# A change to a kernel

A Trainium2 kernel in Tile. Each change is traced through the code before it is run; then its result is given, and at the end why.

## The reference

~~~python
import jax, jax.numpy as jnp
from jax import lax
import numpy as np
D_MODEL = 1024
BATCH = 1
SEQ = 1024
DEPTH = 1
HEAD_DIM = 64
NA_HEADS = 8
NB_HEADS = 8
NB_KV_HEADS = 2
GRID_W = 64
NA_KH_MAX = 8
NA_KW = 16
WIN = 128
BLOCK = 128
ROPE_THETA = 10000.0
D_FF = 2816
EPS = 1e-6
WIDTH_A = NA_HEADS * HEAD_DIM
WIDTH_BQ = NB_HEADS * HEAD_DIM
WIDTH_BKV = NB_KV_HEADS * HEAD_DIM
D_IN = 3 * WIDTH_A + WIDTH_BQ + 2 * WIDTH_BKV + 2 * D_MODEL
SPLITS = (WIDTH_A, 2 * WIDTH_A, 3 * WIDTH_A,
          3 * WIDTH_A + WIDTH_BQ,
          3 * WIDTH_A + WIDTH_BQ + WIDTH_BKV,
          3 * WIDTH_A + WIDTH_BQ + 2 * WIDTH_BKV,
          3 * WIDTH_A + WIDTH_BQ + 2 * WIDTH_BKV + D_MODEL)
kernel_name = "hybrid_natten_swa_gated_macaron"
def rms_norm(x, g):
    xf = x.astype(jnp.float32)
    y = xf * lax.rsqrt(jnp.mean(xf * xf, axis=-1, keepdims=True) + EPS)
    return (y * g.astype(jnp.float32)).astype(x.dtype)
def swiglu(x, w_gate, w_up, w_down):
    return (jax.nn.silu(x @ w_gate) * (x @ w_up)) @ w_down
def rope(x, pos):
    half = x.shape[-1] // 2
    inv = ROPE_THETA ** (-jnp.arange(half, dtype=jnp.float32) / half)
    ang = pos.astype(jnp.float32)[:, None] * inv[None, :]
    cos = jnp.cos(ang)[None, :, None, :]
    sin = jnp.sin(ang)[None, :, None, :]
    x1 = x[..., :half].astype(jnp.float32)
    x2 = x[..., half:].astype(jnp.float32)
    out = jnp.concatenate([x1 * cos - x2 * sin, x2 * cos + x1 * sin], axis=-1)
    return out.astype(x.dtype)
def neighbourhood_attention_2d(q, k, v, rpb):
    B, T, H, dh = q.shape
    rows = T // GRID_W
    kh = min(NA_KH_MAX, rows)
    q = q.reshape(B, rows, GRID_W, H, dh)
    k = k.reshape(B, rows, GRID_W, H, dh)
    v = v.reshape(B, rows, GRID_W, H, dh)
    cols = jnp.arange(GRID_W)
    col_start = jnp.clip(cols - NA_KW // 2, 0, GRID_W - NA_KW)
    col_idx = col_start[:, None] + jnp.arange(NA_KW)[None, :]
    col_off = col_idx - cols[:, None] + (NA_KW - 1)
    rpb = rpb.astype(jnp.float32)
    scale = dh ** -0.5
    def row_block(args):
        r, q_r = args
        rs = jnp.clip(r - kh // 2, 0, rows - kh)
        k_slab = lax.dynamic_slice_in_dim(k, rs, kh, axis=1)
        v_slab = lax.dynamic_slice_in_dim(v, rs, kh, axis=1)
        k_g = k_slab[:, :, col_idx]
        v_g = v_slab[:, :, col_idx]
        row_off = rs + jnp.arange(kh) - r + (NA_KH_MAX - 1)
        bias = rpb[:, row_off[None, :, None], col_off[:, None, :]]
        s = jnp.einsum('bchd,bicjhd->bhcij', q_r, k_g).astype(jnp.float32) * scale
        s = s + bias[None]
        p = jax.nn.softmax(s.reshape(B, H, GRID_W, kh * NA_KW), axis=-1)
        p = p.reshape(B, H, GRID_W, kh, NA_KW).astype(v.dtype)
        return jnp.einsum('bhcij,bicjhd->bchd', p, v_g)
    out = lax.map(row_block, (jnp.arange(rows), jnp.moveaxis(q, 1, 0)))
    return jnp.moveaxis(out, 0, 1).reshape(B, T, H * dh)
def windowed_gqa_sink(q, k, v, sink):
    B, T, Hq, dh = q.shape
    Hkv = k.shape[2]
    G = Hq // Hkv
    nb = T // BLOCK
    qb = q.reshape(B, nb, BLOCK, Hkv, G, dh)
    def band(a):
        ap = jnp.pad(a, ((0, 0), (BLOCK, BLOCK), (0, 0), (0, 0)))
        ab = ap.reshape(B, nb + 2, BLOCK, Hkv, dh)
        return jnp.concatenate([ab[:, :-2], ab[:, 1:-1], ab[:, 2:]], axis=2)
    kb = band(k)
    vb = band(v)
    qpos = jnp.arange(nb)[:, None] * BLOCK + jnp.arange(BLOCK)[None, :]
    kpos = jnp.arange(nb)[:, None] * BLOCK - BLOCK + jnp.arange(3 * BLOCK)[None, :]
    kp = kpos[:, None, :]
    mask = (jnp.abs(qpos[:, :, None] - kp) <= WIN) & (kp >= 0) & (kp < T)
    s = jnp.einsum('bnqhgd,bnkhd->bnhgqk', qb, kb).astype(jnp.float32) * (dh ** -0.5)
    s = jnp.where(mask[None, :, None, None], s, -jnp.inf)
    sink_l = sink.astype(jnp.float32).reshape(Hkv, G)[None, None, :, :, None, None]
    m = jnp.maximum(jnp.max(s, axis=-1, keepdims=True), sink_l)
    e = jnp.exp(s - m)
    p = e / (jnp.sum(e, axis=-1, keepdims=True) + jnp.exp(sink_l - m))
    o = jnp.einsum('bnhgqk,bnkhd->bnqhgd', p.astype(v.dtype), vb)
    return o.reshape(B, T, Hq * dh)
def setup_inputs(seed: int = 0) -> dict:
    key = jax.random.key(seed)
    ks = jax.random.split(key, 20)
    f32 = jnp.float32
    def w(k, shape, fan_in):
        return jax.random.normal(k, shape, f32) * (fan_in ** -0.5)
    def gain(k, shape):
        return 1.0 + 0.02 * jax.random.normal(k, shape, f32)
    return {
        "x": jax.random.normal(ks[0], (BATCH, SEQ, D_MODEL), f32),
        "ffn1_norm": gain(ks[1], (DEPTH, D_MODEL)),
        "ffn1_w_gate": w(ks[2], (DEPTH, D_MODEL, D_FF), D_MODEL),
        "ffn1_w_up": w(ks[3], (DEPTH, D_MODEL, D_FF), D_MODEL),
        "ffn1_w_down": w(ks[4], (DEPTH, D_FF, D_MODEL), D_FF),
        "mix_norm": gain(ks[5], (DEPTH, D_MODEL)),
        "w_in": w(ks[6], (DEPTH, D_MODEL, D_IN), D_MODEL),
        "na_rpb": 0.1 * jax.random.normal(ks[7], (DEPTH, NA_HEADS, 2 * NA_KH_MAX - 1, 2 * NA_KW - 1), f32),
        "sink_logit": 0.5 * jax.random.normal(ks[8], (DEPTH, NB_HEADS), f32),
        "w_branch_a": w(ks[9], (DEPTH, WIDTH_A, D_MODEL), WIDTH_A),
        "w_branch_b": w(ks[10], (DEPTH, WIDTH_BQ, D_MODEL), WIDTH_BQ),
        "w_out": w(ks[11], (DEPTH, D_MODEL, D_MODEL), D_MODEL),
        "ffn2_norm": gain(ks[12], (DEPTH, D_MODEL)),
        "ffn2_w_gate": w(ks[13], (DEPTH, D_MODEL, D_FF), D_MODEL),
        "ffn2_w_up": w(ks[14], (DEPTH, D_MODEL, D_FF), D_MODEL),
        "ffn2_w_down": w(ks[15], (DEPTH, D_FF, D_MODEL), D_FF),
        "final_norm": gain(ks[16], (D_MODEL,)),
    }
def reference(x, ffn1_norm, ffn1_w_gate, ffn1_w_up, ffn1_w_down, mix_norm, w_in, na_rpb,
              sink_logit, w_branch_a, w_branch_b, w_out, ffn2_norm, ffn2_w_gate, ffn2_w_up,
              ffn2_w_down, final_norm):
    B, T, _ = x.shape
    pos = jnp.arange(T)
    h = x
    for l in range(DEPTH):
        h = h + 0.5 * swiglu(rms_norm(h, ffn1_norm[l]), ffn1_w_gate[l], ffn1_w_up[l], ffn1_w_down[l])
        u = rms_norm(h, mix_norm[l])
        z = u @ w_in[l]
        qa, ka, va, qb, kb, vb, ga, gb = jnp.split(z, SPLITS, axis=-1)
        qa = qa.reshape(B, T, NA_HEADS, HEAD_DIM)
        ka = ka.reshape(B, T, NA_HEADS, HEAD_DIM)
        va = va.reshape(B, T, NA_HEADS, HEAD_DIM)
        ya = neighbourhood_attention_2d(qa, ka, va, na_rpb[l])
        qb = rope(qb.reshape(B, T, NB_HEADS, HEAD_DIM), pos)
        kb = rope(kb.reshape(B, T, NB_KV_HEADS, HEAD_DIM), pos)
        vb = vb.reshape(B, T, NB_KV_HEADS, HEAD_DIM)
        yb = windowed_gqa_sink(qb, kb, vb, sink_logit[l])
        merged = jax.nn.sigmoid(ga) * (ya @ w_branch_a[l]) + jax.nn.sigmoid(gb) * (yb @ w_branch_b[l])
        h = h + merged @ w_out[l]
        h = h + 0.5 * swiglu(rms_norm(h, ffn2_norm[l]), ffn2_w_gate[l], ffn2_w_up[l], ffn2_w_down[l])
    return rms_norm(h, final_norm)
_drawn_inputs = setup_inputs
def setup_inputs(seed=0):
    import zlib
    import numpy as np
    out = dict(_drawn_inputs(seed))
    spreads = {}
    factors = {'ffn1_norm': 6.131,
     'mix_norm': 8.0,
     'na_rpb': 7.705,
     'sink_logit': 8.0,
     'ffn2_norm': 7.302,
     'final_norm': 2.86}
    for name, (base, spread) in spreads.items():
        noise = np.random.default_rng([zlib.crc32(name.encode()), seed]).standard_normal(out[name].shape)
        drawn = base * np.exp(spread * noise) if base else spread * noise
        out[name] = __import__('jax').numpy.asarray(drawn.astype(out[name].dtype))
    for name, factor in factors.items():
        out[name] = (out[name] * factor).astype(out[name].dtype)
    return out
~~~

## The kernel

This version passes the check below. Parts that the changes do not touch are left out, as marked.

~~~python
from contextlib import ExitStack
import numpy as np
import concourse.bass as bass
import concourse.tile as tile
from concourse import mybir
from concourse.masks import make_identity
from concourse._compat import with_exitstack
F32 = mybir.dt.float32
F32R = mybir.dt.float32r
AF = mybir.ActivationFunctionType
ALU = mybir.AluOpType
P = 128
T = 1024
D = 1024
NC8 = D // P
NTT = T // P
FF = 2816
NF = FF // P
HD = 64
GW = 64
ROWS = T // GW
NEG = -1.0e30
BIG = 1.0e38
# ... lines 24 to 28 left out
def trunk_kernel(ctx, tc, x, n1, wg1, wu1, wd1, nm, win, rpb, sink, wa, wb, wo,
                 n2, wg2, wu2, wd2, nf, c_rope, c_mask_a, c_mask_b, out):
    nc = tc.nc
    x2 = x.rearrange("b t d -> (b t) d")
    out2 = out.rearrange("b t d -> (b t) d")
    const = ctx.enter_context(tc.tile_pool(name="const", bufs=1))
    main = ctx.enter_context(tc.tile_pool(name="main", bufs=1))
    ps = ctx.enter_context(tc.tile_pool(name="ps", bufs=4, space=bass.MemoryType.PSUM))
    dram = ctx.enter_context(tc.tile_pool(name="dram", bufs=1, space=bass.MemoryType.DRAM))
    uid = [0]
    def nm_(s):
        uid[0] += 1
        return f"{s}_{uid[0]}"
    ident = const.tile([P, P], F32, name="ident")
    make_identity(nc, ident)
# ... lines 44 to 51 stand in the diff
        return main.tile([P, 1024], F32, tag="raw", bufs=4, name=nm_("raw"))
    def xs4():
        return main.tile([P, 1024], F32, tag="xs", bufs=2, name=nm_("xs"))
    def ws4():
        return main.tile([P, 1024], F32R, tag="ws", bufs=8, name=nm_("ws"))
    def split(dst_hi, dst_lo, src, eng=None):
        nc.scalar.copy(dst_hi, src)
        (eng or nc.vector).tensor_tensor(dst_lo, src, f32v(dst_hi), op=ALU.subtract)
    def load_split(h, l, src_ap, a, b):
        n = a * b
        r = raw4()
# ... lines 63 to 65 left out
    def w_cols(w, c0, n=P):
        return w[:, c0:c0 + n].rearrange("(c p) f -> p c f", p=P)
    def load_w(w, c0):
        return load_split(ws4(), ws4(), w_cols(w, c0), w.shape[0] // P, P)
    class Operand:
# ... lines 71 to 74 left out
        def half(self, c, n):
            return self.hi(c)[:, n * 512:(n + 1) * 512], self.lo(c)[:, n * 512:(n + 1) * 512]
        def tile(self, c, t):
            return self.hi(c)[:, t * P:(t + 1) * P], self.lo(c)[:, t * P:(t + 1) * P]
    u = Operand()
    def load_gain(g):
        gb = const.tile([P, 1152], F32, tag="gain", bufs=1, name=nm_("gain"))
        nc.sync.dma_start(gb[:, :D], g.partition_broadcast(P))
        return gb[:, :D]
# ... lines 84 to 86 left out
        nc.scalar.activation(xs, h, AF.Square, accum_out=st[:, 0:1])
# ... lines 88 to 92 left out
    def turned(xs):
        pts = []
        for half in range(2):
            pt = bank("d")
# ... lines 97 to 100 left out
    def to_operand(t, xs):
        for half, pt in enumerate(turned(xs)):
            cs = slice(half * 4, half * 4 + 4)
            ls = slice(8 + half * 4, 12 + half * 4)
            split(ar[:, cs, t * P:(t + 1) * P], ar[:, ls, t * P:(t + 1) * P], pt)
    def mm3(banks, first, last, lhs, rhs, **kw):
        for b, r in zip(banks, rhs):
            nc.tensor.matmul(b, lhs[0], r[0], start=first, stop=False, **kw)
        for b, r in zip(banks, rhs):
            nc.tensor.matmul(b, lhs[0], r[1], start=False, stop=False, **kw)
        for b, r in zip(banks, rhs):
            nc.tensor.matmul(b, lhs[1], r[0], start=False, stop=last, **kw)
    def drain(gen, n=1 << 30):
        for _ in range(n):
# ... lines 115 to 121 stand in the diff
            if t < NTT:
                xs[t] = normed(pre(t), gain)
            if 1 <= t <= NTT:
                turn_tile(t - 1, xs.pop(t - 1))
            if t >= 2:
                post(t - 2)
# ... lines 128 to 131 left out
        return h, l
    def to_strassen(t, xs):
        pa, pb = turned(xs)
        tt = t % 4
        cols = slice(tt * P, (tt + 1) * P)
# ... lines 137 to 152 stand in the diff
        nc.vector.tensor_tensor(t2, pb, t1, op=ALU.subtract)
        nc.vector.tensor_tensor(x11, pb, x12, op=ALU.subtract)
        nc.gpsimd.tensor_tensor(x21, x21, t2, op=ALU.subtract)
        put(T2, t2)
        put(B22, pb)
        put(T1, t1, nc.gpsimd)
# ... lines 159 to 220 stand in the diff
            w = lhs.pop(q)
            h, l = rhs(RIGHT[p])
            if p in ("P1", "P6", "P7", "P4"):
                if p == "P1":
                    bks["W", m] = bank("g")
                b = bks["W", m]
            elif p == "P2":
                b = bks["X", m] = bank("g" if i == 0 else "d")
            else:
                if p == "P5":
                    bks["Y", m] = bank("d")
                b = bks["Y", m]
            for c in range(4):
                cs = slice(c * P, (c + 1) * P)
                mm3([b], c == 0 and p in ("P1", "P2", "P5"), c == 3, (w[:, cs], w[:, 512:][:, cs]),
                    [(h[:, c, :], l[:, c, :])], skip_group_check=True)
                yield
# ... lines 238 to 240 left out
        def after(q):
            i, p, m = seq[q]
            if p in ("P1", "P6"):
                c = snap["11" if p == "P1" else "12", m] = sn()
                nc.scalar.copy(c, bks["W", m])
            elif p == "P5":
                c = snap["22", m] = sn()
                nc.scalar.copy(c, bks["Y", m])
            elif p == "P4":
                if m == 0:
                    snap["21"] = sn()
                    nc.scalar.activation(snap["21"], bks["W", 0], AF.Silu)
                else:
                    emit(i, snap["21"], bks["W", 1], i + NP, 0)
            else:
                key, src = dict(P2=("11", "X"), P7=("22", "W"), P3=("12", "Y"))[p]
                c = snap[key, m]
                nc.vector.tensor_tensor(c, bks[src, m], c, op=ALU.add)
                if m == 0:
# ... lines 260 to 277 stand in the diff
            mm3(bs, i == 0, i == len(hts) - 1, (hh[:, t * P:(t + 1) * P], hl[:, t * P:(t + 1) * P]),
                [(wh[:, n * 512:(n + 1) * 512], wl[:, n * 512:(n + 1) * 512]) for n in range(2)])
        for n in range(2):
            sl = res(t)[:, n * 512:(n + 1) * 512]
            nc.vector.scalar_tensor_tensor(out=sl, in0=bs[n], scalar=scale, in1=sl, op0=ALU.mult, op1=ALU.add)
    def pair_slots(s):
        return ar[:, s, :], ar[:, s + 1, :]
    def load_pair(dst, src):
        r = raw4()
        nc.sync.dma_start(r, src)
        split(dst[0], dst[1], r)
    def down_plan(h_dram, wd):
# ... lines 290 to 292 left out
        for base, n in ((0, 3), (12, 3), (0, 3), (12, 3), (0, 3), (12, 3), (0, 2), (20, 2)):
# ... lines 294 to 296 left out
            for j in range(n):
                f = fs[k + j]
                loads.append(lambda d=hts[j], f=f: load_pair(d, h_dram[f * P:(f + 1) * P, :]))
                loads.append(lambda d=wds[j], f=f: load_pair(d, wd[f * P:(f + 1) * P, :]))
            plan.append((hts, wds, loads))
            k += n
        return plan
    def down_all(plan, src):
        for t in range(NTT):
            nc.sync.dma_start(res(t), src[t * P:(t + 1) * P, :])
        for g in range(len(plan) - 1):
            for t in range(NTT):
                down_tile(t, plan[g][0], plan[g][1], 0.5)
# ... lines 310 to 329 stand in the diff
           for i in range(2)]
    def down1(t):
        down_tile(t, plan[-1][0], plan[-1][1], 0.5)
        nc.gpsimd.dma_start(h_d[t * P:(t + 1) * P, :], res(t))
        return res(t)
    def roped(src, n, t, kc, dst):
# ... lines 336 to 343 stand in the diff
                                       op0=ALU.mult, op1=ALU.mult)
        nc.vector.tensor_tensor(tb[:, :, 32:64], src[:, :, 0:32], sin, op=ALU.mult)
        if n == 8:
            nc.vector.tensor_tensor(dst.rearrange("p (c s d) -> p s c d", c=4, s=2),
                                    ta.rearrange("p (s c) d -> p s c d", s=2),
                                    tb.rearrange("p (s c) d -> p s c d", s=2), op=ALU.add)
        else:
            nc.vector.tensor_tensor(dst.rearrange("p (n d) -> p n d", d=HD), ta, tb, op=ALU.add)
    def stack_q(src, scale, dst):
        for s in range(2):
            a, b = slice(s * HD, s * HD + HD), slice((1 - s) * HD, (1 - s) * HD + HD)
            nc.scalar.activation(dst[s][a], src[a], AF.Copy, scale=scale)
            if scale == 1.0:
                nc.vector.tensor_tensor(dst[s][b], src[a], f32v(dst[s][a]), op=ALU.subtract)
            else:
                nc.vector.scalar_tensor_tensor(out=dst[s][b], in0=src[a], scalar=scale, in1=f32v(dst[s][a]),
                                               op0=ALU.mult, op1=ALU.subtract)
    def stack_k(src, dup, kl, cols):
        for s in range(2):
            a, b = slice(s * HD, s * HD + HD), slice((1 - s) * HD, (1 - s) * HD + HD)
            nc.scalar.copy(dup[s][a, cols], src[a])
# ... lines 365 to 385 stand in the diff
    e_d = dram.tile([8, 8, 31, 24], F32, name="e_d")
    zt = xs4()[:64, :192]
    nc.gpsimd.memset(zt, 0.0)
    e_flat = e_d.rearrange("a h r x -> (a h) r x")
    nc.gpsimd.dma_start(e_flat[:, 0:8, :], zt.rearrange("p (r x) -> p r x", r=8))
# ... lines 391 to 393 left out
    masks = const.tile([P, 1152], F32, tag="gain", bufs=1, name=nm_("masks"))
    mask_a = masks[:, :768].rearrange("p (s k) -> p s k", s=2)
    mask_b = masks[:, 768:]
    nc.sync.dma_start(mask_a, c_mask_a.rearrange("s p k -> p s k"))
    nc.sync.dma_start(mask_b, c_mask_b)
    sk = main.tile([P, 8], F32, name="sk")
    nc.sync.dma_start(sk, sink[0].partition_broadcast(P))
    nsk = main.tile([P, 8], F32, name="nsk")
# ... lines 402 to 404 left out
    def qs_b(t):
        return ar[:, 20 + t, :].rearrange("p (h k) -> p h k", h=8)
    def q_tr(t):
        pt = bank("g")
        for c in range(4):
            nc.tensor.transpose(pt[:, c * P:(c + 1) * P], rotated(t)[:, c * P:(c + 1) * P], ident)
        stack_q(pt.rearrange("p (c t) -> p c t", c=4), 1.0, [qs_b(t)[:, 4 * s:4 * s + 4, :] for s in range(2)])
    for t in range(NTT):
        b = bank("g")
        for c in range(NC8):
            mm3([b], c == 0, c == NC8 - 1, u.tile(c, t), [(wq[c // 2][0][:, c % 2, :], wq[c // 2][1][:, c % 2, :])])
        if t == 0:
            kv_tr(NTT - 1)
        else:
            q_tr(t - 1)
        roped(b.rearrange("p (n d) -> p n d", d=HD), 8, t, 0, rotated(t))
    def perm(a, n):
# ... lines 422 to 428 stand in the diff
            nc.sync.dma_start(braw[r * 8:(r + 1) * 8, :], e_d[:, h, 15 - r:31 - r, :].rearrange("a r x -> a (r x)"))
        for e in range(2):
            nc.vector.tensor_tensor(bias_slot(s)[:, e, :].rearrange("p (d r w) -> p d r w", d=3, r=ROWS),
                                    braw.rearrange("p (r d w) -> p d r w", d=3, w=8),
                                    mask_a[:, e, :].rearrange("p (d r w) -> p d r w", d=3, r=ROWS), op=ALU.add)
# ... lines 434 to 440 stand in the diff
            for c in range(NC8):
                mm3(bs, c == 0, c == NC8 - 1, (w[0][:, c, :], w[1][:, c, :]),
                    [(perm(u.hi(c), n), perm(u.lo(c), n)) for n in range(2)])
                yield
            if base == VA:
                vt = xs4()
                for n in range(2):
                    nc.scalar.copy(vt[:, n * 512:(n + 1) * 512], bs[n])
            elif base == QA:
                for n in range(2):
# ... lines 451 to 457 stand in the diff
                for n in range(2):
                    stack_k(bs[n], kd, kl, slice(n * 512, (n + 1) * 512))
        heads_a[hp] = (qs, kd, kl, va)
    def gate(dc):
        w = load_w(win[0], GA + dc * P)
        bs = [bank("g"), bank("g")]
        for c in range(NC8):
            mm3(bs, c == 0, c == NC8 - 1, (w[0][:, c, :], w[1][:, c, :]), [u.half(c, n) for n in range(2)])
            yield
        gt = xs4()
        for n in range(2):
            nc.scalar.copy(gt[:, n * 512:(n + 1) * 512], bs[n])
        nc.gpsimd.dma_start(g_d[dc * P:(dc + 1) * P, :], gt)
    def filler():
        g = 0
        for ng, hp in ((10, 0), (0, 1), (1, 2), (1, 3), (4, None)):
            for _ in range(ng):
                yield from gate(g)
                g += 1
            if hp is not None:
# ... lines 478 to 629 stand in the diff
        for i in range(2):
            branch(2 * g + i, hts[i])
        return hts
    def load_wo(g):
# ... lines 634 to 638 left out
    for g in range(1, 4):
        cur = out_group(g)
        for t in range(NTT):
            down_tile(t, prev, wds, 1.0)
        prev, wds = cur, load_wo(g)
# ... lines 644 to 657 stand in the diff
        down_tile(t, plan[-1][0], plan[-1][1], 0.5)
        nc.sync.dma_start(out2[t * P:(t + 1) * P, :], normed(res(t), gain))
def _consts():
    half = HD // 2
    inv = np.float32(10000.0) ** (-np.arange(half, dtype=np.float32) / np.float32(half))
    ang = np.arange(T, dtype=np.float32)[:, None] * inv[None, :].astype(np.float32)
    cos = np.cos(ang).astype(np.float32)
    sin = np.sin(ang).astype(np.float32)
    rope = np.stack([cos * np.float32(0.125), sin * np.float32(0.125), cos, sin], axis=1).astype(np.float32)
    r = np.arange(ROWS)
# ... lines 668 to 670 left out
    left = a[None, :] >= a[:, None]
# ... lines 672 to 674 left out
    for cols in ((left, full, right), (full, full, full)):
# ... lines 676 to 681 left out
    mask_b = np.where(np.concatenate([lb, np.ones((P, P), bool), rb], axis=1), 0.0, NEG).astype(np.float32)
# ... lines 683 to 686 left out
def kernel(**inputs):
# ... lines 688 to 693 left out
    for name, v in data.items():
        a = np.ascontiguousarray(v)
        arrays[f"in_{name}_dram"] = a
        args.append(nc.dram_tensor(f"in_{name}_dram", a.shape, mybir.dt.from_np(a.dtype), kind="ExternalInput").ap())
    for i, (shape, dtype) in enumerate(_OUTS):
        dt = mybir.dt.from_np(np.dtype(dtype))
        args.append(nc.dram_tensor(f"out_{i}_dram", shape, dt, kind="ExternalOutput").ap())
# ... lines 701 to 704 left out
~~~

## The check

Each version is built for the chip and then run in the instruction-level simulator with its race detector on. The run must end, and the outputs must be finite and agree with the reference within bounds. A version can fail by a data race, a semaphore race, a deadlock, NaN or inf, wrong values, a read of memory that it has not written, or a refusal by the build. The simulator fills memory that was never written with NaN and refuses most reads of bytes that still belong to an earlier tile. Tile gives a tile its slot at its first write; tiles of one tag take their slots in the order in which the code first writes them, while other ready work may be reordered; a deadlock over slots is found when the kernel is built.

## Change 1, to the kernel above

~~~diff
--- before.py
+++ after.py
@@ -44,8 +44,11 @@
     nhalf = const.tile([P, 1], F32, name="nhalf")
     nc.gpsimd.memset(nhalf, -0.5)
     ar = main.tile([P, 28, 1024], F32R, name="ar")
-    fa = main.tile([P, 8, 1024], F32, name="fa")
-    fa_flat = fa.rearrange("p s k -> p (s k)")
+    fa = main.tile([P, 4096], F32, name="fa")
+    fx = {}
+    def new_fx(k, dt=F32):
+        fx[k] = main.tile([P, 1024], dt, tag=f"fx{k}", bufs=1, name=nm_("fx"))
+        return fx[k]
     def bank(tag):
         return ps.tile([P, 512], F32, tag=tag, name=nm_(tag))
     def raw4():
@@ -115,7 +118,7 @@
             if next(gen, gen) is gen:
                 return
     def res(t):
-        return fa[:, t, :]
+        return fx[t] if t < 4 else fa[:, (t - 4) * 1024:(t - 3) * 1024]
     def transition(pre, gain, turn_tile, post):
         xs = {}
         for t in range(NTT + 2):
@@ -137,16 +140,16 @@
         def put(o, src, eng=None):
             h, l = rhs(o)
             split(h[:, :, cols], l[:, :, cols], src, eng)
-        x11 = fa[:, tt, :512].rearrange("p (c t) -> p c t", c=4)
-        x21 = fa[:, tt, 512:].rearrange("p (c t) -> p c t", c=4)
+        x11 = res(tt)[:, :512].rearrange("p (c t) -> p c t", c=4)
+        x21 = res(tt)[:, 512:].rearrange("p (c t) -> p c t", c=4)
         if t < 4:
             put(B11, pa)
             put(B21, pb)
             nc.scalar.copy(x11, pa)
             nc.scalar.copy(x21, pb)
             return
-        t1 = fa[:, t, :512].rearrange("p (c t) -> p c t", c=4)
-        t2 = fa[:, t, 512:].rearrange("p (c t) -> p c t", c=4)
+        t1 = res(t)[:, :512].rearrange("p (c t) -> p c t", c=4)
+        t2 = res(t)[:, 512:].rearrange("p (c t) -> p c t", c=4)
         x12 = xs4()[:, :512].rearrange("p (c t) -> p c t", c=4)
         nc.scalar.copy(x12, pa)
         nc.vector.tensor_tensor(t1, pa, x11, op=ALU.subtract)
@@ -159,62 +162,49 @@
     def strassen_rest():
         for o, k in ((T3, 0), (T4, 512)):
             h, l = rhs(o)
-            for a in range(2):
-                src = fa[:, 2 * a:2 * a + 2, k:k + 512].rearrange("p t (c k) -> p c t k", c=4)
-                cs = slice(a * 256, (a + 1) * 256)
-                split(h[:, :, cs].rearrange("p c (t k) -> p c t k", t=2), l[:, :, cs].rearrange("p c (t k) -> p c t k", t=2), src)
+            for tt in range(4):
+                cols = slice(tt * P, (tt + 1) * P)
+                split(h[:, :, cols], l[:, :, cols], res(tt)[:, k:k + 512].rearrange("p (c t) -> p c t", c=4))
     NP = NF // 2
-    PRODUCTS = ("P1", "P2", "P6", "P5", "P7", "P3", "P4")
+    PRODUCTS = ("P1", "P2", "P5", "P6", "P7", "P3", "P4")
     RIGHT = dict(P1=B11, P2=B21, P6=T2, P5=T1, P7=T3, P3=B22, P4=T4)
     def hidden(wg, wu, h_dram, at_end):
         seq = [(i, p, m) for i in range(NP) for p in PRODUCTS for m in range(2)]
         ws = (wg, wu)
-        raws, tmps, lhs, snap, bks = {}, {}, {}, {}, {}
+        raws, lhs, snap, bks = {}, {}, {}, {}
         nraw, nsn = [0], [0]
         def raw_slot():
             r = nraw[0] % 6
             nraw[0] += 1
-            return fa[:, 2 + r, :] if r >= 4 else raw4()
+            return res(2 + r) if r >= 4 else raw4()
         def sn():
             order = [8, 9, 10, 11, 0, 1, 2, 3, 4, 5, 6, 7]
             k = order[nsn[0] % 12]
             nsn[0] += 1
-            return fa_flat[:, k * 512:(k + 1) * 512]
+            return res(k // 2)[:, k % 2 * 512:k % 2 * 512 + 512]
+        def load(i, m, half):
+            r = raws[i, m, half] = raw_slot()
+            nc.sync.dma_start(r.rearrange("p (c f) -> p c f", f=P), w_cols(ws[m], (i + half * NP) * P))
         def prep(q):
             if q >= len(seq):
                 return
             i, p, m = seq[q]
-            if p == "P1":
-                rs = []
-                for f in (i, i + NP):
-                    r = raw_slot()
-                    nc.sync.dma_start(r.rearrange("p (c f) -> p c f", f=P), w_cols(ws[m], f * P))
-                    rs.append(r)
-                raws[m] = rs
-            r1, r2 = raws[m]
+            for half in range(2):
+                if (i, m, half) not in raws:
+                    load(i, m, half)
+            r1, r2 = raws[i, m, 0], raws[i, m, 1]
             a11, a12, a21, a22 = r1[:, :512], r1[:, 512:], r2[:, :512], r2[:, 512:]
-            if p == "P1":
-                src = a11
-            elif p == "P2":
-                src = a12
-            elif p == "P6":
-                tmps[m] = xs4()
-                s1, s2 = tmps[m][:, :512], tmps[m][:, 512:]
+            s1 = None
+            if p == "P5":
+                s1 = main.tile([P, 512], F32, tag="s1", bufs=1, name=nm_("s1"))
                 nc.vector.tensor_tensor(s1, a21, a22, op=ALU.add)
-                nc.vector.tensor_tensor(s2, s1, a11, op=ALU.subtract)
-                src = s2
-            elif p == "P5":
-                src = tmps[m][:, :512]
-            elif p == "P7":
+            elif p == "P3":
+                nc.vector.tensor_tensor(a12, a12, a11, op=ALU.subtract)
+            w = ws4()
+            split(w[:, :512], w[:, 512:], dict(P1=a11, P2=a12, P5=s1, P6=a11, P7=a21, P3=a12, P4=a22)[p])
+            if p == "P5":
                 nc.vector.tensor_tensor(a21, a11, a21, op=ALU.subtract)
-                src = a21
-            elif p == "P3":
-                nc.vector.tensor_tensor(a12, a12, tmps[m][:, 512:], op=ALU.subtract)
-                src = a12
-            else:
-                src = a22
-            w = ws4()
-            split(w[:, :512], w[:, 512:], src)
+                nc.vector.tensor_tensor(a11, s1, a11, op=ALU.subtract)
             lhs[q] = w
         def multiply(q):
             i, p, m = seq[q]
@@ -260,18 +250,29 @@
                     nc.scalar.activation(c, c, AF.Silu)
                 else:
                     emit(i, snap[key, 0], c, i + (NP if key == "22" else 0), 0 if key == "11" else 1)
-        AHEAD = 7
-        for q in range(AHEAD):
-            prep(q)
-        yield
-        tailn = 8
-        for q in range(len(seq)):
-            prep(q + AHEAD)
-            yield from multiply(q)
-            after(q)
-            left = len(seq) - 1 - q
-            if left < tailn and at_end:
-                at_end.pop(0)()
+        done = [0]
+        def prep_until(n):
+            while done[0] < min(n, len(seq)):
+                prep(done[0])
+                done[0] += 1
+        def run():
+            for q in range(len(seq)):
+                prep_until(q + 1 if q < 4 else q + 8)
+                yield from multiply(q)
+                after(q)
+                if len(seq) - q <= 8 and at_end:
+                    at_end.pop(0)()
+        return load, prep_until, run()
+    def behind(hid, start):
+        load, prep_until, run = hid
+        def post(t):
+            if t >= 3:
+                drain(run, 4)
+            if t == start:
+                prep_until(4)
+            elif t >= 5:
+                prep_until(2 * t - 4)
+        return post
     def down_tile(t, hts, wds, scale):
         bs = [bank("dg"[t % 2]) for _ in range(2)]
         for i, ((hh, hl), (wh, wl)) in enumerate(zip(hts, wds)):
@@ -310,20 +311,29 @@
                 if plan[g + 1][2]:
                     plan[g + 1][2].pop(0)()
     hid = dram.tile([FF, T], F32, name="hid")
-    gain = load_gain(n1[0])
-    for t in range(NTT):
-        nc.sync.dma_start(res(t), x2[t * P:(t + 1) * P, :])
+    for t in range(4):
+        new_fx(t)
     plan = down_plan(hid, wd1[0])
     hg = hidden(wg1[0], wu1[0], hid, plan[0][2])
-    drain(hg, 1)
-    transition(res, gain, to_strassen, lambda t: drain(hg, 4 if t >= 3 else 0))
+    def load_x(t):
+        nc.sync.dma_start(res(t), x2[t * P:(t + 1) * P, :])
+    load_x(0)
+    gain = load_gain(n1[0])
+    for t in range(1, 4):
+        load_x(t)
+    for m in range(2):
+        hg[0](0, m, 0)
+    for t in range(4, NTT):
+        load_x(t)
+    for m in range(2):
+        hg[0](0, m, 1)
+    transition(res, gain, to_strassen, behind(hg, 2))
     strassen_rest()
-    drain(hg)
+    drain(hg[2])
     down_all(plan, x2)
     h_d = dram.tile([T, D], F32, name="h_d")
     gain = load_gain(nm[0])
-    rope = fa[:, 0, :].rearrange("p (t k d) -> p t k d", t=NTT, k=4)
-    v_b = fa[:, 2, :].rearrange("p (t d) -> p t d", t=NTT)
+    mix = {}
     kd_b = [ar[:, 16, :], ar[:, 17, :]]
     kl_b = ar[:, 18, :]
     wkv = [load_split(ws4(), ws4(), win[0, i * 512:(i + 1) * 512, KVB:KVB + 256].rearrange("(c p) f -> p c f", p=P), 4, 256)
@@ -336,8 +346,8 @@
         tab = xs4()
         ta = tab[:, :n * HD].rearrange("p (n d) -> p n d", d=HD)
         tb = tab[:, 512:512 + n * HD].rearrange("p (n d) -> p n d", d=HD)
-        cos = rope[:, t, kc, :].unsqueeze(1).unsqueeze(1).to_broadcast([P, n, 2, 32])
-        sin = rope[:, t, kc + 1, :].unsqueeze(1).to_broadcast([P, n, 32])
+        cos = mix["rope"][:, t, kc, :].unsqueeze(1).unsqueeze(1).to_broadcast([P, n, 2, 32])
+        sin = mix["rope"][:, t, kc + 1, :].unsqueeze(1).to_broadcast([P, n, 32])
         nc.vector.tensor_tensor(ta.rearrange("p n (h d) -> p n h d", h=2),
                                 src.rearrange("p n (h d) -> p n h d", h=2), cos, op=ALU.mult)
         nc.vector.scalar_tensor_tensor(out=tb[:, :, 0:32], in0=src[:, :, 32:64], scalar=-1.0, in1=sin,
@@ -365,21 +375,30 @@
             nc.scalar.copy(dup[s][b, cols], src[a])
             nc.vector.tensor_tensor(kl[a, cols], src[a], f32v(dup[s][a, cols]), op=ALU.subtract)
     def rotated(t):
-        return fa[:, 1, (t % 2) * 512:(t % 2) * 512 + 512]
+        return mix["rot"][:, (t % 2) * 512:(t % 2) * 512 + 512]
     def kv_tr(t):
         pt = bank("g")
         nc.tensor.transpose(pt[:, :P], rotated(t)[:, :P], ident)
         stack_k(pt[:, :P], kd_b, kl_b, slice(t * P, (t + 1) * P))
+    def k_rot(t):
+        b = mix.pop(("kv", t))
+        split(mix["vb"][0][:, t, :], mix["vb"][1][:, t, :], b[:, 128:256])
+        roped(b[:, :P].rearrange("p (n d) -> p n d", d=HD), 2, t, 2, rotated(t)[:, :P])
     def post1(t):
         if t == 0:
-            nc.sync.dma_start(rope, c_rope.rearrange("(t p) k d -> p t k d", p=P))
+            mix["vb"] = [new_fx(k, F32R).rearrange("p (t d) -> p t d", t=NTT) for k in (0, 1)]
+        elif t == 1:
+            mix["rope"] = new_fx(2).rearrange("p (t k d) -> p t k d", t=NTT, k=4)
+            nc.sync.dma_start(mix["rope"], c_rope.rearrange("(t p) k d -> p t k d", p=P))
+            mix["rot"] = new_fx(3)
+            k_rot(0)
         b = bank("g")
         for c in range(NC8):
             mm3([b[:, :256]], c == 0, c == NC8 - 1, u.tile(c, t), [(wkv[c // 4][0][:, c % 4, :], wkv[c // 4][1][:, c % 4, :])])
+        mix["kv", t] = b
         if t:
             kv_tr(t - 1)
-        nc.scalar.copy(v_b[:, t, :], b[:, 128:256])
-        roped(b[:, :P].rearrange("p (n d) -> p n d", d=HD), 2, t, 2, rotated(t)[:, :P])
+            k_rot(t)
     transition(down1, gain, to_operand, post1)
     y_d = dram.tile([D, T], F32, name="y_d")
     g_d = dram.tile([2 * D, T], F32, name="g_d")
@@ -422,7 +441,7 @@
         return a.rearrange("p (r b w) -> p b r w", r=ROWS, w=8)[:, 4 * n:4 * n + 4]
     heads_a = {}
     def bias_slot(s):
-        return fa[:, 3 + s, :768].rearrange("p (e k) -> p e k", e=2)
+        return fa[:, 768 * s:768 * s + 768].rearrange("p (e k) -> p e k", e=2)
     def load_bias(s, h):
         braw = raw4()[:, :384]
         for r in range(ROWS):
@@ -434,7 +453,7 @@
     def project_a(hp):
         slots = [ar[:, k, :] for k in ((20, 21, 22, 23, 24) if hp % 2 == 0 else (25, 26, 27, 19, 16))]
         qs, kd, kl = slots[0:2], slots[2:4], slots[4]
-        va = fa[:, hp % 2, :].rearrange("p (b d) -> p b d", d=P)
+        va = [new_fx(k, F32R).rearrange("p (b d) -> p b d", d=P) for k in ((2, 3) if hp % 2 == 0 else (0, 1))]
         for base in (VA, QA, KA):
             w = load_w(win[0], base + hp * P)
             bs = [bank("g"), bank("g")]
@@ -451,7 +470,8 @@
                     pt = bank("d")
                     for i in range(4):
                         nc.tensor.transpose(pt[:, i * P:(i + 1) * P], vt[:, (4 * n + i) * P:(4 * n + i + 1) * P], ident)
-                    nc.scalar.copy(va[:, 4 * n:4 * n + 4, :], pt.rearrange("p (b d) -> p b d", d=P))
+                    bl = slice(4 * n, 4 * n + 4)
+                    split(va[0][:, bl, :], va[1][:, bl, :], pt.rearrange("p (b d) -> p b d", d=P))
                 for n in range(2):
                     stack_q(bs[n], 0.125, [q[:, n * 512:(n + 1) * 512] for q in qs])
             else:
@@ -478,152 +498,141 @@
                 yield from project_a(hp)
     fill = filler()
     nfill = 16 * 8 + 4 * 24
-    def small(name):
-        return main.tile([P, 8], F32, tag=name, bufs=2, name=nm_(name))
-    def batch_b(j):
-        def units():
-            for h in range(8):
-                s = h // 4
-                rows = slice(s * HD, s * HD + HD)
-                yield dict(slot=h, j=j, qs=qs_b(j)[:, h, :], qh=qs_b(j)[rows, h, :], kd=kd_b[s], kl=kl_b[rows],
-                           v=lambda k, s=s: v_b[:, k, s * HD:s * HD + HD], in1=mask_b, init=nsk[:, h:h + 1])
-        def done(ob, nmx, ssum):
-            es = small("es")
-            nc.vector.tensor_tensor(es, sk, nmx, op=ALU.add)
-            nc.scalar.activation(es, es, AF.Exp)
-            nc.vector.tensor_tensor(ssum, ssum, es, op=ALU.add)
-        def write(yt):
-            yts = xs4()[:, :512]
-            nc.scalar.copy(yts, yt)
-            nc.gpsimd.dma_start(y_d[:512, j * P:(j + 1) * P].rearrange("(c p) t -> p c t", p=P),
-                                yts.rearrange("p (c t) -> p c t", c=4))
-        return units, done, write
+    def small(name, n=2):
+        return main.tile([P, 2], F32, tag=name, bufs=n, name=nm_(name))
     ybox = {}
-    def batch_a(hp, jg):
-        def units():
+    def units_b():
+        for j in range(NTT):
+            for c in range(4):
+                def write(s, o, j=j, c=c):
+                    if c == 0 and s == 0:
+                        ybox["b"] = xs4()[:, :512].rearrange("p (c t) -> p c t", c=4)
+                    rows = slice(s * HD, s * HD + HD)
+                    nc.scalar.copy(ybox["b"][rows, c, :], o)
+                    if c == 3 and s == 1:
+                        nc.gpsimd.dma_start(y_d[:512, j * P:(j + 1) * P].rearrange("(c p) t -> p c t", p=P), ybox["b"])
+                yield dict(j=j, q=[(qs_b(j)[:, 4 * s + c, :], qs_b(j)[s * HD:s * HD + HD, 4 * s + c, :]) for s in range(2)],
+                           kd=kd_b, kl=kl_b, v=mix["vb"], bias=[mask_b] * 2, sink=[nsk[:, 4 * s + c:4 * s + c + 1] for s in range(2)],
+                           write=write)
+    def units_a():
+        for hp in range(4):
             while hp not in heads_a:
                 drain(fill, 1)
             qs, kd, kl, va = heads_a[hp]
-            if jg == 0:
-                for s in range(2):
-                    load_bias(s, 2 * hp + s)
-            for jj in range(4):
-                j = jg * 4 + jj
+            for s in range(2):
+                load_bias(s, 2 * hp + s)
+            for j in range(NTT):
+                def write(s, o, j=j, hp=hp):
+                    y = fa[:, 3072:4096]
+                    rows = slice(s * HD, s * HD + HD)
+                    nc.scalar.copy(y[rows].rearrange("p (r b w) -> p r b w", r=ROWS, w=8)[:, :, j, :],
+                                   o.rearrange("p (r w) -> p r w", w=8))
+                    if j == NTT - 1 and s == 1:
+                        nc.gpsimd.dma_start(y_d[512 + hp * P:512 + (hp + 1) * P, :], y)
                 edge = 1 if j in (0, NTT - 1) else 0
-                for s in range(2):
-                    rows = slice(s * HD, s * HD + HD)
-                    tj = slice(j * P, (j + 1) * P)
-                    yield dict(slot=jj * 2 + s, j=j, qs=qs[s][:, tj], qh=qs[s][rows, tj], kd=kd[s], kl=kl[rows],
-                               v=lambda k, s=s: va[:, k, s * HD:s * HD + HD], in1=bias_slot(s)[:, edge, :], init=BIG)
-        def write(yt):
-            yv = yt.rearrange("p (b r w) -> p r b w", b=4, w=8)
-            ya = xs4()[:, :512]
-            nc.scalar.copy(ya.rearrange("p (r b w) -> p r b w", b=4, w=8), yv)
-            nc.gpsimd.dma_start(y_d[512 + hp * P:512 + (hp + 1) * P, :].rearrange("p (r g x) -> p r g x", r=ROWS, g=2)[:, :, jg, :],
-                                ya.rearrange("p (r x) -> p r x", r=ROWS))
-        return units, lambda *a: None, write
-    A0 = 5 * 1024
-    def scores(un, bt, k):
-        k0, k1 = max(un["j"] - 1, 0), min(un["j"] + 2, NTT)
+                tj = slice(j * P, (j + 1) * P)
+                yield dict(j=j, q=[(qs[s][:, tj], qs[s][s * HD:s * HD + HD, tj]) for s in range(2)], kd=kd, kl=kl, v=va,
+                           bias=[bias_slot(s)[:, edge, :] for s in range(2)], sink=None, write=write)
+    def scores(un):
+        j = un["j"]
+        k0, k1 = max(j - 1, 0), min(j + 2, NTT)
         nw = (k1 - k0) * P
-        ks = slice(k0 * P, k1 * P)
-        moff = (k0 - un["j"] + 1) * P
-        sl = slice(un["slot"], un["slot"] + 1)
-        s = bank("d")
-        nc.tensor.matmul(s[:, :nw], un["qs"], un["kd"][:, ks], start=True, stop=False)
-        nc.tensor.matmul(s[:, :nw], un["qh"], un["kl"][:, ks], start=False, stop=True)
-        sm = fa_flat[:, A0 + (k % 2) * 384:][:, :384]
-        nc.vector.tensor_tensor_reduce(out=sm[:, :nw], in0=s[:, :nw], in1=un["in1"][:, moff:moff + nw], scale=-1.0,
-                                       scalar=un["init"], op0=ALU.add, op1=ALU.min, accum_out=bt["nmx"][:, sl])
-        pr = fa_flat[:, A0 + 768 + (k % 2) * 384:][:, :384]
-        nc.scalar.activation(pr[:, :nw], sm[:, :nw], AF.Exp, scale=-1.0, bias=bt["nmx"][:, sl],
-                             accum_out=bt["ssum"][:, sl])
-        un.update(pr=pr, k0=k0, nk=k1 - k0, bt=bt, pts=fa_flat[:, A0 + 1536 + (k % 2) * 384:][:, :384])
+        moff = (k0 - j + 1) * P
+        ext = 0 if un["sink"] is None else 1
+        nmx, ssum, rc = small("nmx"), small("ssum"), small("rc")
+        un.update(k0=k0, nk=k1 - k0, pr=[])
+        for s in range(2):
+            b = bank("d")
+            nc.tensor.matmul(b[:, :nw], un["q"][s][0], un["kd"][s][:, k0 * P:k1 * P], start=True, stop=False)
+            nc.tensor.matmul(b[:, :nw], un["q"][s][1], un["kl"][s * HD:s * HD + HD, k0 * P:k1 * P], start=False, stop=True)
+            sm = fa[:, 1536 + s * (384 + ext):][:, :ext + nw]
+            pr = fa[:, 1536 + (2 + s) * (384 + ext):][:, :ext + nw]
+            if ext:
+                nc.vector.tensor_copy(sm[:, 0:1], un["sink"][s])
+            nc.vector.tensor_tensor_reduce(out=sm[:, ext:], in0=b[:, :nw], in1=un["bias"][s][:, moff:moff + nw], scale=-1.0,
+                                           scalar=un["sink"][s] if ext else BIG, op0=ALU.add, op1=ALU.min,
+                                           accum_out=nmx[:, s:s + 1])
+            nc.scalar.activation(pr, sm, AF.Exp, scale=-1.0, bias=nmx[:, s:s + 1], accum_out=ssum[:, s:s + 1])
+            un["pr"].append(pr[:, ext:])
+        nc.vector.reciprocal(rc, ssum)
+        for s in range(2):
+            nc.vector.tensor_scalar_mul(un["pr"][s], un["pr"][s], rc[:, s:s + 1])
     def turn(un):
-        pt = bank("d")
+        nk = un["nk"]
+        un["p"] = [ws4()[:, :768].rearrange("p (k s t) -> p k s t", k=3, s=2) for _ in range(2)]
+        for s in range(2):
+            pt = bank("d")
+            for i in range(nk):
+                nc.tensor.transpose(pt[:, i * P:(i + 1) * P], un["pr"][s][:, i * P:(i + 1) * P], ident)
+            split(un["p"][0][:, :nk, s, :], un["p"][1][:, :nk, s, :], pt[:, :nk * P].rearrange("p (k t) -> p k t", k=nk))
+    def values(un):
+        b = bank("g")
+        o = b[:, :256].rearrange("p (s t) -> p s t", s=2)
         for i in range(un["nk"]):
-            nc.tensor.transpose(pt[:, i * P:(i + 1) * P], un["pr"][:, i * P:(i + 1) * P], ident)
-        nc.scalar.copy(un["pts"][:, :un["nk"] * P], pt[:, :un["nk"] * P])
-    def values(un):
-        bt = un["bt"]
-        if "ob" not in bt:
-            bt["ob"] = bank("g")
-        for i in range(un["nk"]):
-            nc.tensor.matmul(bt["ob"][:, un["slot"] * HD:(un["slot"] + 1) * HD], un["pts"][:, i * P:(i + 1) * P],
-                             un["v"](un["k0"] + i), start=(i == 0), stop=(i == un["nk"] - 1))
-    def finish(bt):
-        bt["done"](bt["ob"], bt["nmx"], bt["ssum"])
-        rc = small("rc")
-        nc.vector.reciprocal(rc, bt["ssum"])
-        bt["y"] = fa_flat[:, A0 + 2304:][:, :512]
-        nc.vector.tensor_tensor(bt["y"].rearrange("p (s d) -> p s d", d=HD),
-                                bt["ob"].rearrange("p (s d) -> p s d", d=HD),
-                                rc.unsqueeze(2).to_broadcast([P, 8, HD]), op=ALU.mult)
-    def write_y(bt):
-        yt = bank("d")
-        for c in range(4):
-            nc.tensor.transpose(yt[:, c * P:(c + 1) * P], bt["y"][:, c * P:(c + 1) * P], ident)
-        bt["write"](yt)
+            mm3([o], i == 0, i == un["nk"] - 1, [v[:, un["k0"] + i, :] for v in un["v"]], [[p[:, i] for p in un["p"]]])
+        for s in range(2):
+            un["write"](s, o[s * HD:s * HD + HD, s, :])
+    q_tr(NTT - 1)
+    pipe = []
+    rate = (nfill - 8) / 64.0
+    spent = 0.0
+    def filling(share):
+        nonlocal spent
+        spent += rate * share
+        drain(fill, int(spent))
+        spent -= int(spent)
     def all_units():
-        for make in [lambda j=j: batch_b(j) for j in range(NTT)] + \
-                    [lambda hp=hp, jg=jg: batch_a(hp, jg) for hp in range(4) for jg in range(2)]:
-            units, done, write = make()
-            bt = dict(done=done, write=write, nmx=small("nmx"), ssum=small("ssum"))
-            n = 0
-            for un in units():
-                n += 1
-                yield un, bt, n == 8
-    q_tr(NTT - 1)
-    pipe, ended = [], []
+        yield from units_b()
+        yield from units_a()
     source = all_units()
-    rate = (nfill - 8) / 128.0
-    spent, k = 0.0, 0
     while True:
         got = next(source, None)
         if got is not None:
-            scores(got[0], got[1], k)
-            k += 1
+            scores(got)
         pipe.insert(0, got)
-        spent += rate / 2
-        drain(fill, int(spent))
-        spent -= int(spent)
+        filling(0.5)
         if len(pipe) > 1 and pipe[1] is not None:
-            turn(pipe[1][0])
-        while ended:
-            write_y(ended.pop())
-        spent += rate / 2
-        drain(fill, int(spent))
-        spent -= int(spent)
+            turn(pipe[1])
+        filling(0.5)
         if len(pipe) > 2 and pipe[2] is not None:
-            values(pipe[2][0])
-            if pipe[2][2]:
-                finish(pipe[2][1])
-                ended.append(pipe[2][1])
+            values(pipe[2])
         pipe = pipe[:3]
-        if got is None and not any(pipe) and not ended:
+        if not any(pipe):
             break
     drain(fill)
-    for t in range(NTT):
-        nc.sync.dma_start(res(t), h_d[t * P:(t + 1) * P, :])
     for c in range(NC8):
         load_pair((u.hi(c), u.lo(c)), y_d[c * P:(c + 1) * P, :])
-    def branch(dc, dst):
-        ms = []
-        for w, i, g0 in ((wb, 0, D), (wa, 4, 0)):
-            r = raw4()
-            nc.sync.dma_start(r, g_d[g0 + dc * P:g0 + (dc + 1) * P, :])
-            nc.scalar.activation(r, r, AF.Sigmoid)
-            ww = load_w(w[0], dc * P)
-            bs = [bank("g"), bank("g")]
-            for c in range(4):
-                mm3(bs, c == 0, c == 3, (ww[0][:, c, :], ww[1][:, c, :]), [u.half(i + c, n) for n in range(2)])
-            m = xs4()
-            for n in range(2):
-                sl = slice(n * 512, (n + 1) * 512)
-                nc.vector.tensor_tensor(m[:, sl], bs[n], r[:, sl], op=ALU.mult)
-            ms.append(m)
-        nc.vector.tensor_tensor(ms[1], ms[1], ms[0], op=ALU.add)
-        split(dst[0], dst[1], ms[1])
+    for t in range(NTT):
+        if t < 4:
+            new_fx(t)
+        nc.sync.dma_start(res(t), h_d[t * P:(t + 1) * P, :])
+    def branch_half(dc, half):
+        i, g0 = ((0, D), (4, 0))[half]
+        r = raw4()
+        nc.sync.dma_start(r, g_d[g0 + dc * P:g0 + (dc + 1) * P, :])
+        nc.scalar.activation(r, r, AF.Sigmoid)
+        rw, h, l = raw4()[:, :512].rearrange("p (c f) -> p c f", f=P), ws4(), ws4()
+        cols = slice(dc * P, (dc + 1) * P)
+        if half == 0:
+            for s in range(2):
+                nc.sync.dma_start(rw[s * HD:s * HD + HD], wb[0, s * 256:s * 256 + 256, cols].rearrange("(c p) f -> p c f", p=HD))
+        else:
+            nc.sync.dma_start(rw, w_cols(wa[0], dc * P))
+        hv, lv = [w[:, :512].rearrange("p (c f) -> p c f", f=P) for w in (h, l)]
+        split(hv, lv, rw)
+        bs = [bank("g"), bank("g")]
+        for c in range(4):
+            mm3(bs, c == 0, c == 3, (hv[:, c, :], lv[:, c, :]), [u.half(i + c, n) for n in range(2)])
+        m = xs4()
+        for n in range(2):
+            sl = slice(n * 512, (n + 1) * 512)
+            nc.vector.tensor_tensor(m[:, sl], bs[n], r[:, sl], op=ALU.mult)
+        return m
+    def branch(dc, dst, mb=None):
+        mb = branch_half(dc, 0) if mb is None else mb
+        ma = branch_half(dc, 1)
+        nc.vector.tensor_tensor(ma, ma, mb, op=ALU.add)
+        split(dst[0], dst[1], ma)
     def out_group(g):
         base = 16 if g % 2 else 20
         hts = [pair_slots(base), pair_slots(base + 2)]
@@ -644,14 +653,14 @@
     gain = load_gain(n2[0])
     plan = down_plan(hid, wd2[0])
     hg = hidden(wg2[0], wu2[0], hid, plan[0][2])
-    drain(hg, 1)
+    hg[1](4)
     def down2(t):
         down_tile(t, prev, wds, 1.0)
         nc.gpsimd.dma_start(h_d[t * P:(t + 1) * P, :], res(t))
         return res(t)
-    transition(down2, gain, to_strassen, lambda t: drain(hg, 4 if t >= 3 else 0))
+    transition(down2, gain, to_strassen, behind(hg, -1))
     strassen_rest()
-    drain(hg)
+    drain(hg[2])
     down_all(plan, h_d)
     gain = load_gain(nf)
     for t in range(NTT):
~~~

### Trace

1. The hunks in order.
- `fa` shrinks from [P, 8, 1024] to [P, 4096]; four tagged tiles `fx0`..`fx3` (bufs=1) take the other half; `res(t)` maps to either.
- `to_strassen` and `strassen_rest` address through `res`.
- `hidden`: product order P1, P2, P5, P6, P7, P3, P4; raws keyed (i, m, half); one `s1` tile; `prep_until`, `run`, `behind`.
- Start: loads of x and weights interleaved.
- Mix: `vb` (hi, lo) in fx0/fx1, rope in fx2, rotated in fx3; `k_rot` is delayed for t=0.
- `bias_slot` moves to fa columns 0..1535; `va` becomes an fx pair.
- Attention: 64 two-head units replace batches of eight; normalisation before the transpose; split values; `sm`, `pr`, `y` in `fa`.
- `branch_half`, with permuted rows of `wb`; the second FFN uses `behind(hg, -1)`.

2. Space. In bytes per partition: ar 114688, fa 16384, fx 16384, raw 16384, xs 8192, ws 32768, ident 512, gain 4608, s1 2048 make 211968. The Trainium skill's SBUF page leaves about 208 KiB, or about 212,800. That leaves about 800 for the small tiles: `nhalf`, `sk` and `nsk` at 32 each, and three tags of two at 32 each (192), 288 in all. The statistics tile is in left-out lines, but several 32-byte slots still fit. No refusal shows.

3. Product order. Does the in-place arithmetic survive the new order? At P5, `s1` = a21 + a22 is split; then `a21` = a11 - a21, then `a11` = s1 - a11. P6 takes a11 = S2, P7 takes a21 = S3, P3 takes a12 - S2, P4 takes a22. P1 and P2 were split before. In PSUM, W is started by P1, X by P2 and Y by P5; the "22" snapshot follows P5 and the "12" snapshot follows P6, so the sums are unchanged. Closed by `cs, c == 0 and p in ("P1", "P2", "P5")`.

4. Operands in time? `post(7)` runs in iteration 9, after `turn_tile(7)` in iteration 8, and there `run` reaches q=4, P5 with T1. q=0 runs at `post(3)`, when B11 is complete. T3 and T4 are needed at q=8 and later, after `strassen_rest`. The snapshot of q=0 goes to the first half of res(4) at `post(4)`, after `turn_tile(4)` read t1 there. Sound.

5. Slots of raw and ws. prep(14) is the first to use res(6) and res(7), at q=7, after the transition. prep(15) takes the fifth raw tile, after preps 0..13 finished with i=0. At q=4, `prep_until(12)` leaves q=4..11 live in eight ws slots, and the matmuls of q=3 are already issued. No cycle.

6. fx lifetimes at the mix. post1(0) is in iteration 2, after down1(2); post1(1) is in iteration 3, after down1(3). So fx0..fx3 are renamed only after their residual rows were last read. `mix["kv", 0]` is written in iteration 2 and read by `k_rot(0)` before the next `b`. `kv_tr(0)` comes after `k_rot(0)`. Closed.

7. Does `project_a(1)` overwrite `vb` in fx0/fx1 too early? The rate is 216/64 = 3.375 nexts per iteration. Ten gates take 80 nexts and project_a(0) takes 81..104. project_a(1) reaches its QA branch, which writes `va`, at next 121. The last B unit (31) has `values` in iteration 33, after floor(34 × 3.375) = 114 nexts. 121 comes later. For hp=2 the write is at 153 against 141, for hp=3 at 185 against 168. Safe.

8. The `xs` tag (bufs=2) holds `ybox["b"]` over four units. For j=1 it is first written after 23 nexts and last after 33, with gate tiles at 25 and 33 in between. The tile at 25 is released after its DMA, and slots are allocated from a free pool, so the tile at 33 can take that one. The `vt` of project_a(0), live over nexts 89..97, meets the ybox of j=6 from 91 on: two live tiles, two slots. No deadlock shows.

9. The score buffers. The removed code had `pr = fa_flat[:, A0 + 768 + (k % 2) * 384:]`, alternating. The new lines are `sm = fa[:, 1536 + s * (384 + ext):]` and `pr = fa[:, 1536 + (2 + s) * (384 + ext):]`; `s` is only the head within the unit. Every B unit writes pr at columns 2306 and 2691, every A unit at 2304 and 2688. Who reads them, and when? The loop does `scores(got)`, then `pipe.insert(0, got)`, then `turn(pipe[1])`.
- Iteration 0: scores(u0) writes pr; the pipe holds u0 only, so there is no turn.
- Iteration 1: scores(u1) writes the same bytes; then `turn(pipe[1])` = turn(u0) reads `un["pr"][s]`, which now holds u1's probabilities.
- Iteration 20: scores(u20) overwrites, then turn(u19) reads u20's.
- Iteration 64: `got` is None, so turn(u63) reads its own.
So 63 of 64 units transpose the next unit's probabilities.

10. Could tile tracking rescue this? `fa` is one tile with no renaming. The tracker keeps code order: the write of scores(u1) precedes the read of turn(u0), and that order is enforced. That rules out a race but fixes the wrong data on every schedule. `un["pr"]` stores views, not copies, and the `tensor_scalar_mul` by `rc` also happens inside `scores`, before the overwrite.

11. Are the values finite? u0's turn reads columns 0..255 of normalised exponentials of u1 (same j, next head). From j=6 to j=7 the third block (256..383) is left from the earlier unit, still written and finite. From B to A the view is shifted by a few columns, over bytes written before. No NaN and no unwritten read.

12. Size of the error. Head c of B is weighted with head c+1's softmax, and the fourth with the next block's; in A, block j gets block j+1's weights. With gains and sinks scaled by about 8 the softmaxes differ strongly between heads and blocks. The error enters `y_d`, both branches and `h`, far beyond rounding.

13. Remaining places. pr of a B unit ends at 1536 + 4 × 385 = 3076, over y at 3072, but y is first written in iteration 34, after B's last turn in iteration 32. The sink column satisfies exp(-sm + nmx) with sm = -sink. In `values`, v columns s*64+d meet o rows of the same s. The `wb` rows s*256 + c*64 + p match ybox's layout. `new_fx` before the reload of h follows `drain(fill)`. These hold.

14. Weighing: space, product order, fx lifetimes and slots close. The single-buffered `pr`, overwritten before its transpose, is certain on every schedule and ordered, so the run should end with finite outputs that disagree with the reference.

Verdict before the run: it gives wrong values (chance of passing: 3 in 100).

### Result

The version gave wrong values.

~~~text
output 0 (1, 1024, 1024): relative error 8.077e-01 (under 2e-2 is asked for); farthest at (0, 150, 112): 6.247618198394775 for -5.725708484649658
~~~

## Trying a fix

Step 9 found this fault: `scores` for the next unit replaces `pr` before `turn` reads it. That fits the 8.077e-01 at output 0, whose largest difference is 6.247618198394775 for -5.725708484649658. The repair must keep two units' probabilities; exponentiating in place frees the needed columns.

~~~diff
--- before.py
+++ after.py
@@ -534,5 +534,5 @@
                 yield dict(j=j, q=[(qs[s][:, tj], qs[s][s * HD:s * HD + HD, tj]) for s in range(2)], kd=kd, kl=kl, v=va,
                            bias=[bias_slot(s)[:, edge, :] for s in range(2)], sink=None, write=write)
-    def scores(un):
+    def scores(un, k):
         j = un["j"]
         k0, k1 = max(j - 1, 0), min(j + 2, NTT)
@@ -546,6 +546,6 @@
             nc.tensor.matmul(b[:, :nw], un["q"][s][0], un["kd"][s][:, k0 * P:k1 * P], start=True, stop=False)
             nc.tensor.matmul(b[:, :nw], un["q"][s][1], un["kl"][s * HD:s * HD + HD, k0 * P:k1 * P], start=False, stop=True)
-            sm = fa[:, 1536 + s * (384 + ext):][:, :ext + nw]
-            pr = fa[:, 1536 + (2 + s) * (384 + ext):][:, :ext + nw]
+            sm = fa[:, 1536 + (k % 2 * 2 + s) * (384 + ext):][:, :ext + nw]
+            pr = sm
             if ext:
                 nc.vector.tensor_copy(sm[:, 0:1], un["sink"][s])
@@ -586,8 +586,10 @@
         yield from units_a()
     source = all_units()
+    count = 0
     while True:
         got = next(source, None)
         if got is not None:
-            scores(got)
+            scores(got, count)
+            count += 1
         pipe.insert(0, got)
         filling(0.5)
~~~

Unit k is turned in iteration k + 1, and its columns are next written in iteration k + 2. Four areas of 384 columns end at 3072, just below `y`; B's end at 3076, but `y` is first written after B's last turn. At the change to A, unit 31 starts at 2306 while unit 32 ends at 2304. The in-place exponential matches the existing Silu form. The remaining risk is a second numerical fault hidden by the first. Chance of passing: 88 in 100.

The patched version passed the check.

The pass confirms that two alternating copies remove the wrong values; the patched version was not run on a chip. The patch cures the fault and keeps the two-head units. It gives up the separate `sm`: a unit's reduction now waits for the transposes of the unit two before it. Calling `turn(pipe[1])` ahead of `scores`, with the index adapted, would also cure it with one copy, so the statement before the run that the repair must keep two units' probabilities was too strict: that holds only while `scores` comes first. No hunk was tested alone.

## Why change 1 failed

The rule is in the code: a buffer that `turn` reads one trip of the loop later needs two copies, because `scores` of the following unit comes first in code order. Before the change, `(k % 2) * 384` in the offset of `pr` supplied them. `fa` is one tile, so its tracked accesses keep that order. A chip would be harmed too, since the wrong order is the program's own.

The trace in hindsight. The verdict was right, and for the real cause. Step 9 decided it by running trips 0, 1, 20 and 64 of the loop; step 10 separated an ordered overwrite from a race. Both hold, and so do the column numbers 2306 and 2691 for B and 2304 and 2688 for A.

The patched version keeps the product order, the fx lifetimes and the `xs` rotation, so the doubts of steps 3 to 8 are settled for the check. It also keeps the B units' end at column 3076, over `y` at 3072, which step 13 closed by iterations 32 and 34. Step 2 rested partly on the left-out statistics tile.

To carry over. When a software pipeline is reshaped and scratch lives at fixed offsets of one tile, check for each buffer whether the next trip's write comes before the late stage's read in code order. Where a removed `k % 2` in an offset leaves the late read after the next trip's write, either restore an alternation or move the read ahead of that write.
